# A change to a kernel

A Trainium2 kernel in raw Bass. Each change is traced through the code before it is run; then its result is given, and at the end why.

## The inputs

From the reference program:

~~~python
D_MODEL = 2048
BATCH = 1
SEQ = 256
DEPTH = 1
GRID_W = 64
CTX_LEN = 256
EPS = 1e-6
F32 = jnp.float32
SSD_D_INNER = 2048
SSD_HEADDIM = 64
SSD_HEADS = SSD_D_INNER // SSD_HEADDIM
SSD_GROUPS = 4
SSD_STATE = 128
SSD_CHUNK = 128
SSD_CONV = 5
SSD_GN = SSD_GROUPS * SSD_STATE
SSD_XBC = SSD_D_INNER + 2 * SSD_GN
HY_WIDTH = 2048
HY_ORDER = 2
HY_SHORT = 3
HY_EMB = 33
HY_BANDS = (HY_EMB - 1) // 2
HY_FILTER_HIDDEN = 64
HY_DECAY_TARGET = 1e-2
HY_FAST_DECAY_PCT = 0.3
HY_SLOW_DECAY_PCT = 1.5
N_BRANCH = 2
COL_Z = 0
COL_XBC = COL_Z + SSD_D_INNER
COL_DT = COL_XBC + SSD_XBC
COL_HY = COL_DT + 2 * SSD_HEADS
COL_GATE = COL_HY + (HY_ORDER + 1) * HY_WIDTH
IN_COLS = COL_GATE + N_BRANCH * D_MODEL
MOE_GROUPS = 4
MOE_PER_GROUP = 4
MOE_EXPERTS = MOE_GROUPS * MOE_PER_GROUP
MOE_HIDDEN = 512
MOE_TOPK = 2
kernel_name = 'hybrid_ssd_hyena_hmoe_dit_block'
~~~

The reference program's inputs, by name, type and shape:

~~~text
x: float32 [1, 256, 2048]
c: float32 [1, 2048]
ctx: float32 [1, 256, 2048]
c_ctx: float32 [2048]
ada_w: float32 [1, 2048, 12288]
ada_b: float32 [1, 12288]
norm1_g: float32 [1, 2048]
w_in: float32 [1, 2048, 15424]
ssd_conv_w: float32 [1, 5, 3072]
ssd_conv_b: float32 [1, 3072]
ssd_dt_bias: float32 [1, 2, 32]
ssd_a_log: float32 [1, 2, 32]
ssd_d: float32 [1, 32]
ssd_norm_g: float32 [1, 2048]
w_ssd_out: float32 [1, 2048, 2048]
hy_conv_w: float32 [1, 3, 6144]
hy_conv_b: float32 [1, 6144]
hy_f_w1: float32 [1, 33, 64]
hy_f_b1: float32 [1, 64]
hy_f_freq1: float32 [1, 64]
hy_f_w2: float32 [1, 64, 64]
hy_f_b2: float32 [1, 64]
hy_f_freq2: float32 [1, 64]
hy_f_w3: float32 [1, 64, 8192]
hy_bias: float32 [1, 2, 2048]
w_hy_out: float32 [1, 2048, 2048]
gate_b: float32 [1, 4096]
w_o: float32 [1, 2048, 2048]
norm2_g: float32 [1, 2048]
moe_w_rg: float32 [1, 2048, 4]
moe_b_rg: float32 [1, 4]
moe_w_re: float32 [1, 2048, 16]
moe_b_re: float32 [1, 16]
moe_w_gate: float32 [1, 16, 2048, 512]
moe_w_up: float32 [1, 16, 2048, 512]
moe_w_down: float32 [1, 16, 512, 2048]
final_g: float32 [2048]
~~~

## The kernel

This version passes the check below. Parts that the changes do not touch are left out, as marked.

~~~python
import math
from contextlib import ExitStack
import numpy as np
import concourse.bass as bass
from concourse import mybir
F32 = mybir.dt.float32
F32R = mybir.dt.float32r
ACT = mybir.ActivationFunctionType
ALU = mybir.AluOpType
AX_X = mybir.AxisListType.X
ds = bass.ds
P = 128
D = 2048
L = 256
KT = D // P
TT = L // P
GRID_W = 64
ROWS = L // GRID_W
EPS = 1e-6
HEADS, HDIM, GROUPS, STATE, CONV = 32, 64, 4, 128, 5
GH = HEADS // GROUPS
GC = GH * HDIM
# ... lines 23 to 25 left out
COL_DT = COL_XBC + XBC
COL_HY = COL_DT + 2 * HEADS
HY_SHORT = 3
COL_GATE = COL_HY + 3 * D
FILT, EMB = 64, 33
EXPERTS, PER, HID = 16, 4, 512
MG = EXPERTS // PER
SUB = 1024
RAW, HL = 8, 4
# ... lines 35 to 42 left out
VEC_AT, _n = {}, 0
for _name, _rows in VEC_ROWS:
    VEC_AT[_name] = _n
# ... lines 46 to 68 left out
    at = L / 2 - 0.5 - n
# ... lines 70 to 83 left out
        self.sem, self.base, self.i, self.per, self.local = sem, 0, None, 0, 0
    def inc(self, ins):
        ins.then_inc(self.sem, 1)
        self.local += 1
        return self.at()
    def at(self, back=0):
        n = self.base + self.local - back
        return n if self.i is None else self.i * self.per + n
    def own(self, eng, ins):
        eng.wait_ge(self.sem, self.inc(ins))
    def enter(self, i, per, start=0):
        self.base, self.local, self.i, self.per = self.base + self.local - start * per, 0, i, per
    def leave(self, end):
        assert self.local == self.per, (self.local, self.per)
        self.base, self.local, self.i = self.base + end * self.per, 0, None
class Box:
    pass
# ... lines 101 to 104 left out
        self.k, self.done = k, 0
        self.full = [sem(f"raw_full{s}") for s in range(RAW)]
        self.slots_free = sem("slots_free")
        self.w_used, self.hi_ready, self.lo_ready = sem("w_used"), sem("hi_ready"), sem("lo_ready")
        self.base = 0
    def slot(self, j, a):
        return self.k.raw[:, j % RAW, :].rearrange("p (a n) -> p a n", a=a)
    def hi(self, j, a):
        return self.k.w_hi[:, j % HL, :].rearrange("p (a n) -> p a n", a=a)
    def lo(self, j, a):
        return self.k.w_lo[:, j % HL, :].rearrange("p (a n) -> p a n", a=a)
# ... lines 116 to 120 left out
        base = self.base if used is self.lo_ready else 0
# ... lines 122 to 137 left out
    def split_hi(self, act, i, per, j):
        self.wait_full(act, i, per, j)
        act.wait_ge(self.w_used, i * per + (j + 1 + self.base))
        act.activation(self.k.w_hi[:, j % HL, :], self.k.raw[:, j % RAW, :], ACT.Copy).then_inc(self.hi_ready, 1)
    def split_lo(self, dve, i, per, j):
        dve.wait_ge(self.hi_ready, i * per + (j + 1 + self.base))
        dve.tensor_tensor(self.k.w_lo[:, j % HL, :], self.k.raw[:, j % RAW, :],
                          self.k.w_hi[:, j % HL, :].bitcast(F32), ALU.subtract).then_inc(self.lo_ready, 1)
def mm3(pe, out, lhs, rhs, start, stop):
    pe.matmul(out, lhs[0], rhs[0], start=start, stop=False)
    pe.matmul(out, lhs[0], rhs[1], start=False, stop=False)
    return pe.matmul(out, lhs[1], rhs[0], start=False, stop=stop)
def build(nc, io, consts):
    ctx = ExitStack()
    with ctx:
# ... lines 153 to 155 left out
        def place(name, shape, dt=F32, at=None):
            size = -(-4 * int(np.prod(shape[1:])) // 32) * 32
            where = addr[0] if at is None else at
            t = nc.alloc_sbuf_tensor_at(name, list(shape), dt, offset=where)
            assert where + size <= end, (name, where + size - end)
            if at is None:
                addr[0] += size
            k.where[name] = (where, where + size)
            return t
# ... lines 165 to 168 left out
        def sems(phase, *names):
            return [sem(f"{phase}_{n}") for n in names]
        k.where = {}
        k.pool_turn = sem("pool_turn")
        k.own = Steps(sem("dve_own"))
        k.psum = [ctx.enter_context(nc.psum_tensor(f"bank{b}", [P, 512], F32)) for b in range(8)]
# ... lines 175 to 177 left out
        k.h_hi = place("h_hi", [P, 2, KT, L], F32R)
        k.h_lo = place("h_lo", [P, 2, KT, L], F32R)
        k.tri = place("tri", [P, 6, P])
        k.ident, k.upper, k.lower, k.below, k.above, k.ones = (k.tri[:, n, :] for n in range(6))
        k.vcol = place("vcol", [P, VEC_SLOTS * P])
# ... lines 183 to 187 left out
        st = Stream(k, sem)
        def vec(name, tile, of=None):
            c = VEC_AT[name] + tile
            return k.vcol[:, c:c + 1] if of is None else k.vcol[of, c:c + 1]
        ada_w = wview(io["ada_w"][0])
        w_in = wview(io["w_in"][0])
# ... lines 194 to 210 left out
        def z_src(i, j):
            return row_src(w_in, 0, GC, i, j)
# ... lines 213 to 221 left out
        full = place("p1_full", [P, 4, 512], at=k.where["p1_toks"][0])
# ... lines 223 to 225 left out
        (s.in_rows, s.in_c, s.in_tok, s.in_small, s.colT, s.cols, s.cact, s.raw_used, s.mrow, s.mT, s.mod, s.act, s.h1mm, s.h1arg, s.hm, s.tokT, s.xt, s.fulls, s.hi, s.lo, s.norm) = sems(
            "p1", "in_rows", "in_c", "in_tok", "in_small", "colT", "cols", "cact", "raw_used", "mrow", "mT", "mod", "act",
            "h1mm", "h1arg", "hm", "tokT", "xt", "fulls", "hi", "lo", "norm")
# ... lines 229 to 422 left out
            def _(sp):
                sp.dma_start(wdt[:], w_in[:, :, COL_DT:COL_HY]).then_inc(s.wdt, 16)
                st.feed(sp, 6, 8, xbc_src, st.lo_ready, lambda j: ada_src(2, j))
                sp.wait_ge(s.wdt, 16)
            @block.gpsimd
            def _(pool):
                pool.memset(pad[:], 0.0).then_inc(s.zeroed, 1)
# ... lines 430 to 447 left out
                def turn(i, p):
                    pe.wait_ge(s.silud, i * 4 + 2 * p + 4)
                    pe.wait_ge(s.tok_copied, i * 4 + 2 * p + 2)
                    for c in range(2):
                        for t in range(4):
                            tr = pe.transpose(k.psum[4 + 2 * p + c][:, t * P:(t + 1) * P],
                                              k.xbc_act[:, 2 * p + c, t * P:(t + 1) * P], k.ident)
                        tr.then_inc(s.turned, 1)
# ... lines 456 to 567 left out
        ch, cl = k.where["h_hi"][0] + 4 * KT * L, k.where["h_lo"][0] + 4 * KT * L
# ... lines 569 to 592 left out
        brow = place("p3_brow", [P, 512], at=after("p3_arow"))
# ... lines 594 to 603 left out
        with nc.Block() as block:
            @block.sync
            def _(sp):
                sp.dma_start(bc[:, 0:2, :], io["ssd_dt_bias"].rearrange("a b h -> a (b h)")[0]
                             .partition_broadcast(P).rearrange("p (b h) -> p b h", b=2)).then_inc(s.bc, 16)
                sp.dma_start(bc[:, 2:4, :], io["ssd_a_log"].rearrange("a b h -> a (b h)")[0]
                             .partition_broadcast(P).rearrange("p (b h) -> p b h", b=2)).then_inc(s.bc, 16)
                sp.dma_start(bc[:, 4, :], io["ssd_d"][0].partition_broadcast(P)).then_inc(s.bc, 16)
                st.feed(sp, GROUPS, 32, lambda i, j: ada_src(i + 2, j), s.ada_used, lambda j: z_src(0, j))
# ... lines 613 to 770 left out
            def _(dve):
# ... lines 772 to 814 left out
                with dve.Fori(0, GROUPS) as g:
# ... lines 816 to 887 left out
                    dve.sem_inc(s.ydone, 1)
                    own.leave(GROUPS)
        st.done += 128
        k.ys_hi = place("ys_hi", [P, KT, L], F32R, at=free)
        k.ys_lo = place("ys_lo", [P, KT, L], F32R, at=after("ys_hi"))
        low = after("ys_lo")
        gz = place("p4_gz", [P, TT, GC], at=low)
# ... lines 895 to 905 stand in the diff
                    return w_in[:, 4 * j:4 * j + 4, ds(i * 256 + COL_GATE + half * D, 256)]
# ... lines 907 to 1030 stand in the diff
            s = Box()
            s.gated, s.merged = sems(
                f"p{phase}", "gated", "merged")
            with nc.Block() as block:
                @block.sync
                def _(sp):
                    st.feed(sp, 8, 8, src, st.lo_ready, following)
                @block.tensor
                def _(pe):
                    with pe.Fori(0, 8) as i:
                        for j in range(8):
# ... lines 1042 to 1046 left out
                            for c in range(2):
                                for kk in range(4):
# ... lines 1049 to 1051 left out
                                    cols = slice(c * P, (c + 1) * P)
# ... lines 1053 to 1057 left out
                def _(act):
                    act.sem_inc(s.gated, 1)
                    with act.Fori(0, 8) as i:
                        for j in range(8):
                            st.split_hi(act, i, 8, j)
                            if j == 7:
                                act.wait_ge(s.merged, i + 1)
                                for c in range(2):
                                    ins = act.activation(
                                        g[:, c, :], k.psum[c][:, 0:L], ACT.Sigmoid,
                                        bias=k.vcol[:, ds(i * 2 + (VEC_AT["gate_b"] + half * KT + c), 1)])
                                ins.then_inc(s.gated, 1)
                @block.vector
                def _(dve):
                    own = k.own
                    dve.sem_inc(s.merged, 1)
                    def merge(i):
# ... lines 1075 to 1088 left out
                    with dve.Fori(1, 8) as i:
# ... lines 1090 to 1093 left out
                        for j in range(4, 8):
                            st.split_lo(dve, i, 8, j)
                        own.leave(8)
# ... lines 1097 to 1159 stand in the diff
        decay = place("p6_decay", [P, 4, 512], at=after("p6_idft"))
        assert after("p6_decay") <= ch + 4 * KT * L
        brow = place("p6_brow", [1, 512], at=k.where["tri"][0] + 4 * P)
# ... lines 1163 to 1167 left out
        fold = place("p6_fold", [P, 4, 2, P], at=after("p6_x2"))
        tok = place("p6_tok", [P, 2, 512], at=after("p6_fold"))
        hs = place("p6_hs", [P, 4, 512], at=after("p6_tok"))
# ... lines 1171 to 1194 stand in the diff
                        pool.dma_start(w3[b * FILT:(b + 1) * FILT, :], w3_d[:, o, b, cols]).then_inc(s.w3, 16)
                    pool.dma_start(brow[:], io["hy_bias"][0, o:o + 1, cols]).then_inc(s.w3, 16)
                def load_decay(i):
                    pool.dma_start(decay[:], consts["decay"][:, :, i * 512:(i + 1) * 512]).then_inc(s.decay, 16)
                def fold_v(i):
# ... lines 1200 to 1203 left out
                    pool.tensor_tensor(fold[:, :, 1, :], v[:, :, 0:P], v[:, :, 255:127:-1],
                                       ALU.subtract).then_inc(s.folded, 1)
                def fold_z(i):
                    pool.wait_ge(s.z2, i + 1)
                    pool.wait_ge(s.turned, 2 * i + 1)
                    pool.tensor_tensor(fold[:, :, 0, :], x1[:, :, 0:P], x1[:, :, 255:127:-1], ALU.add)
                    pool.tensor_tensor(fold[:, :, 1, :], x1[:, :, 0:P], x1[:, :, 255:127:-1],
                                       ALU.subtract).then_inc(s.folded, 1)
# ... lines 1212 to 1228 stand in the diff
                pool.dma_start(spec[:], consts["spec"]).then_inc(s.tables, 16)
# ... lines 1230 to 1242 stand in the diff
                        fold_v(i)
# ... lines 1244 to 1255 stand in the diff
                                kt = 4 * q + kk
                                cols = slice(c * P, (c + 1) * P)
                                mm = mm3(pe, k.psum[2 * (b % 2) + c][:, 0:L],
                                         (st.hi(j, 4)[:, kk, cols], st.lo(j, 4)[:, kk, cols]),
# ... lines 1260 to 1265 stand in the diff
                    for m in range(4):
                        if m >= 2:
                            pe.wait_ge(s.hmul, 4 * n + m - 1)
                        f = slice((m % 2) * FILT, (m % 2 + 1) * FILT)
                        pe.matmul(k.psum[6 + m % 2][:], k.hmid[f, (m // 2) * P:(m // 2 + 1) * P], w3[f, :],
                                  start=True, stop=True).then_inc(s.hgen, 1)
# ... lines 1272 to 1285 left out
                def turn(n):
                    pe.wait_ge(s.folded, n + 1)
                    if n % 2 == 0 and n:
                        pe.wait_ge(s.full, n // 2)
                    for part in range(2):
                        for c in range(4):
                            tr = pe.transpose(k.psum[4 + part][:, c * P:(c + 1) * P], fold[:, c, part, :], k.ident)
                    tr.then_inc(s.turned, 1)
# ... lines 1294 to 1306 left out
                for i in range(5):
                    first, second = 2 * i - 2, 2 * i - 1
                    for pp in range(lanes(i)):
# ... lines 1310 to 1324 left out
                        if i < 4 and pp == 4:
                            filters(2 * i)
                            turn(2 * i)
                        if i < 4 and pp == 5:
# ... lines 1329 to 1337 stand in the diff
                        for c in range(2):
                            dst = pad[:, c, :].rearrange("p (r n) -> p r n", r=ROWS)[:, :, 2:2 + GRID_W]
                            ins = act.activation(dst, k.psum[2 * (b % 2) + c][:, 0:L]
                                                 .rearrange("p (r n) -> p r n", r=ROWS), ACT.Copy)
                    else:
                        g = b - 24
                        act.wait_ge(s.folded, 7)
# ... lines 1345 to 1351 stand in the diff
                def absolute(n):
                    act.wait_ge(s.hmul, 4 * n + 4)
                    act.activation(ktab[:], hs[:], ACT.Abs).then_inc(s.nabs, 1)
                def keep_spectrum(n):
                    for m in range(4):
                        act.wait_ge(s.kmm, 4 * n + m + 1)
                        act.activation(ktab[:, m, :], k.psum[6 + m % 2][:], ACT.Copy).then_inc(s.kcopy, 1)
                def keep_turned(n):
# ... lines 1360 to 1364 left out
                    ins.then_inc(s.tcopied, 1)
                def highs(i):
                    act.wait_ge(s.full, i + 1)
                    act.activation(k.ys_hi[:, 4 * i:4 * i + 4, :], x2[:], ACT.Copy).then_inc(s.hi, 1)
                for i in range(5):
                    first, second = 2 * i - 2, 2 * i - 1
# ... lines 1371 to 1380 stand in the diff
                            absolute(second)
                        if i and pp == 3:
# ... lines 1383 to 1389 left out
                            keep_turned(2 * i)
                copy_out(NB - 1)
# ... lines 1392 to 1400 stand in the diff
                    i, part, half = b // 6, b % 6 // 2, b % 2
                    dve.wait_ge(s.padded, b + 1)
# ... lines 1403 to 1419 left out
                    for t in (1, 2):
                        for c in range(2):
# ... lines 1422 to 1424 left out
                            if t == 1:
                                own.inc(ins)
# ... lines 1427 to 1433 stand in the diff
                        dve.wait_ge(s.decay, 16 * (n // 2) + 16)
                    if n:
                        dve.wait_ge(s.vmm, n)
                    for m in range(4):
                        dve.wait_ge(s.hgen, 4 * n + m + 1)
                        dve.tensor_tensor(hs[:, m, :], k.psum[6 + m % 2][:], decay[:, m, :],
                                          ALU.mult).then_inc(s.hmul, 1)
# ... lines 1441 to 1453 stand in the diff
                    kre, kim = [ktab[:, 0, :], ktab[:, 1, :]], [ktab[:, 2, :], ktab[:, 3, :]]
                    yre, yim = [hs[:, 0, :], hs[:, 1, :]], [hs[:, 2, :], hs[:, 3, :]]
# ... lines 1456 to 1477 left out
                def scaled(n, x):
# ... lines 1479 to 1483 left out
                def lows(i):
                    dve.wait_ge(s.hi, i + 1)
                    own.own(dve, dve.tensor_tensor(k.ys_lo[:, 4 * i:4 * i + 4, :], x2[:],
                                                   k.ys_hi[:, 4 * i:4 * i + 4, :].bitcast(F32), ALU.subtract))
                for i in range(5):
                    first, second = 2 * i - 2, 2 * i - 1
                    for pp in range(lanes(i)):
# ... lines 1491 to 1498 left out
                        if b > 24:
                            merge(b - 25)
# ... lines 1501 to 1519 stand in the diff
        gated_projection(7, 1, hyo_src, lambda j: wo_src(0, j))
        hh = k.where["h_hi"][0]
# ... lines 1522 to 1529 left out
        (s.in_b, s.hi, s.lo, s.read) = sems(
            "p9", "in_b", "hi", "lo", "read")
        with nc.Block() as block:
            @block.sync
            def _(sp):
                st.feed(sp, 4, 8, wo_src, st.lo_ready, None)
            @block.gpsimd
            def _(pool):
                for n, dst in enumerate((gt1, sh2, sc2, gt2)):
                    pool.dma_start(dst[:], k.ada_rows[n * D:(n + 1) * D].partition_broadcast(P)).then_inc(s.in_b, 16)
                    if n == 0:
                        pool.dma_start(k.x[:], io["x"][0].rearrange("(t p) d -> p t d", p=P)).then_inc(s.in_b, 16)
                pool.wait_ge(s.in_b, 80)
            @block.tensor
            def _(pe):
                with pe.Fori(0, 4) as i:
                    pe.wait_ge(s.read, i + 1)
                    for j in range(8):
                        pe.wait_ge(st.lo_ready, i * 8 + j + 1 + st.base)
                        pe.wait_ge(s.lo, j + 1)
                        for kk in range(2):
                            kt = 2 * j + kk
                            for t in range(TT):
                                tok = slice(t * P, (t + 1) * P)
# ... lines 1554 to 1557 left out
            def _(act):
                for j in range(8):
                    act.activation(k.ys_hi[:, 2 * j:2 * j + 2, :], k.merged[:, 2 * j:2 * j + 2, :],
                                   ACT.Copy).then_inc(s.hi, 1)
                    st.split_hi(act, 0, 8, j)
                with act.Fori(1, 4) as i:
                    for j in range(8):
                        st.split_hi(act, i, 8, j)
            @block.vector
            def _(dve):
                own = k.own
                dve.sem_inc(s.read, 1)
                def residual(i):
# ... lines 1571 to 1575 left out
                    for t in range(TT):
                        cols = k.x[:, t, ds(i * 512, 512)]
# ... lines 1578 to 1601 left out
        full = place("p10_full", [P, 4, L], at=after("p10_wr"))
# ... lines 1603 to 1615 left out
        first = nc.alloc_sbuf_tensor_at("first", [P, MG], mybir.dt.int32, offset=after("lcomb"))
        assert after("lcomb") + 4 * MG <= end
        k.macc = place("macc", [P, TT, D], at=k.where["h2"][0])
        squares = place("squares", [P, TT, D], at=hh)
# ... lines 1620 to 1660 left out
            def _(sp):
                sp.wait_ge(s.first, 1)
                base = [sp.value_load(first[0:1, q:q + 1], min_val=0, max_val=EXPERTS - PER) for q in range(MG)]
                for n in range(24 * EXPERTS):
                    if n >= RAW:
                        sp.wait_ge(st.lo_ready, n - RAW + 1 + st.base)
                    st.load(sp, n, expert_src(n, base))
                for t in range(TT):
                    sp.wait_ge(s.ready, t + 1)
                    sp.dma_start(io["out"][0, t * P:(t + 1) * P, :], k.x[:, t, :]).then_inc(s.stored, 16)
                sp.wait_ge(s.stored, 16 * TT)
# ... lines 1672 to 1735 left out
                def project(e, slab, q, bank):
                    n = slab(e, q)
                    pe.wait_ge(st.lo_ready, n + 1 + st.base)
                    for kk in range(2):
                        kt = 2 * q + kk
                        for t in range(tiles_of(e)):
                            mm = mm3(pe, k.psum[bank + t][:], acts(e, kt, t),
                                     (st.hi(n, 2)[:, kk, :], st.lo(n, 2)[:, kk, :]), kt == 0, kt == KT - 1)
                    mm.then_inc(st.w_used, 1)
# ... lines 1745 to 2070 left out
def kernel(**inputs):
# ... lines 2072 to 2075 left out
    for name, value in inputs.items():
# ... lines 2077 to 2080 left out
        io[name] = nc.dram_tensor("in_" + name, a.shape, F32, kind="ExternalInput").ap()
# ... lines 2082 to 2084 left out
    io["out"] = nc.dram_tensor("out", (1, L, D), F32, kind="ExternalOutput").ap()
# ... lines 2086 to 2088 left out
~~~

## The check

Each version is built for the chip and then run in the instruction-level simulator with its race detector on. The run must end, and the outputs must be finite and agree with the reference within bounds. A version can fail by a data race, a semaphore race, a deadlock, NaN or inf, wrong values, a read of memory that it has not written, or a refusal by the build. The simulator fills memory that was never written with NaN and refuses most reads of bytes that still belong to an earlier tile. The race detector takes semaphore waits and drains, with what follows from them, as order. Queue order serves between TensorE's matmuls and transposes, except in the row-tile case below; on another engine it does not order a compute instruction's write after an earlier compute instruction's read, whatever the distance. It also counts as data races, when nothing orders them, two engines on one PSUM bank and 32-partition quadrant, reads included; two matmuls from different row tiles of one tiling mode into one bank and quadrant; and two Pool instructions in which different Q7 cores both read or both write the same 16 partitions, the cores being counted from each operand's start partition. A wait on an engine's compute instruction covers its earlier compute instructions. Most reads of SBUF or PSUM bytes last written under another tensor's name are refused, padding included.

## Change 1, to the kernel above

~~~diff
--- before.py
+++ after.py
@@ -895,11 +895,10 @@
         sq = place("p4_sq", [P, GC], at=after("p4_gz"))
         full4 = place("p4_full", [P, 4, L], at=after("p4_sq"))
         nrm = place("p4_nrm", [P, 8], at=after("p4_full"))
-        s = Box()
-        (s.gate, s.yz, s.sq, s.ms, s.root, s.scaled, s.turned, s.full, s.hi,
-         s.lo) = sems(
-            "p4", "gate", "yz", "sq", "ms", "root", "scaled", "turned", "full",
-            "hi", "lo")
+        k.merged = place("merged", [P, KT, L], at=cl)
+        z = Box()
+        (z.gate, z.yz, z.sq, z.ms, z.root, z.scaled, z.turned, z.full, z.hi, z.lo, z.sig, z.kept, z.kept0) = sems(
+            "p4", "gate", "yz", "sq", "ms", "root", "scaled", "turned", "full", "hi", "lo", "sig", "kept", "kept0")
         def gate_out_src(half, w_out):
             def src(i, j):
                 if j < 4:
@@ -907,124 +906,27 @@
                 return w_out[:, 4 * (j - 4):4 * (j - 4) + 4, ds(i * 256, 256)]
             return src
         w_ssd = wview(io["w_ssd_out"][0])
-        def ssd_out_src(i, j):
-            return w_ssd[:, 4 * (j % 4):4 * (j % 4) + 4, ds(i * 512 + (j // 4) * 256, 256)]
+        def gate_src(g, q):
+            return w_in[:, 4 * q:4 * q + 4, ds(g * 256 + COL_GATE, 256)]
+        def ssd_out_src(b, q):
+            return w_ssd[:, 4 * q:4 * q + 4, b * 256:(b + 1) * 256]
+        def hy_src(j):
+            i, part, b = j // 24, j % 24 // 8, j % 8
+            return w_in[:, 4 * (b % 4):4 * (b % 4) + 4, ds(i * 512 + COL_HY + part * D + (b // 4) * 256, 256)]
+        GATE0, OUT0, HY0, GATE1 = 32, 36, 68, 164
+        def out_step(n):
+            return ((0, 0), (0, 1), (0, 2), (1, 0), (1, 1), (1, 2), (0, 3), (1, 3))[n] if n < 8 else (n // 4, n % 4)
+        def branch_src(i, n):
+            if n < GATE0:
+                return z_src(n // 8, n % 8)
+            if n < OUT0:
+                return gate_src(0, n - GATE0)
+            if n < HY0:
+                return ssd_out_src(*out_step(n - OUT0))
+            if n < GATE1:
+                return hy_src(n - HY0)
+            return gate_src(1 + (n - GATE1) // 4, n % 4)
         hyo_src = gate_out_src(1, wview(io["w_hy_out"][0]))
-        with nc.Block() as block:
-            @block.sync
-            def _(sp):
-                st.feed(sp, GROUPS, 8, z_src, st.lo_ready, lambda j: ssd_out_src(0, j))
-            @block.tensor
-            def _(pe):
-                def project(i):
-                    pe.wait_ge(s.gate, i + 1)
-                    for j in range(8):
-                        pe.wait_ge(st.lo_ready, i * 8 + j + 1 + st.base)
-                        for kk in range(2):
-                            kt = 2 * j + kk
-                            for t in range(TT):
-                                tok = slice(t * P, (t + 1) * P)
-                                mm = mm3(pe, k.psum[t][:], (k.h_hi[:, 0, kt, tok], k.h_lo[:, 0, kt, tok]),
-                                         (st.hi(j, 2)[:, kk, :], st.lo(j, 2)[:, kk, :]), kt == 0, kt == KT - 1)
-                        mm.then_inc(st.w_used, 1)
-                def turn(i):
-                    pe.wait_ge(s.scaled, i + 1)
-                    pe.wait_ge(s.full, i + 1)
-                    for c in range(4):
-                        for t in range(TT):
-                            tr = pe.transpose(k.psum[2 + c // 2][:, (c % 2) * L + t * P:(c % 2) * L + (t + 1) * P],
-                                              gz[:, t, c * P:(c + 1) * P], k.ident)
-                    tr.then_inc(s.turned, 1)
-                project(0)
-                with pe.Fori(1, GROUPS) as i:
-                    project(i)
-                    turn(i - 1)
-                turn(GROUPS - 1)
-            @block.scalar
-            def _(act):
-                act.sem_inc(s.gate, 1)
-                def gate(i):
-                    act.wait_ge(st.w_used, i * 8 + 8 + HL + st.base)
-                    act.wait_ge(s.turned, i + 1)
-                    for t in range(TT):
-                        ins = act.activation(gz[:, t, :], k.psum[t][:], ACT.Silu)
-                    ins.then_inc(s.gate, 1)
-                def squares(i):
-                    act.wait_ge(s.yz, i + 1)
-                    for t in range(TT):
-                        if t == 1:
-                            act.wait_ge(s.sq, i * 2 + 1)
-                        act.activation(sq[:], gz[:, t, :], ACT.Square, accum_out=nrm[:, t:t + 1]).then_inc(s.sq, 1)
-                def root(i):
-                    act.wait_ge(s.ms, i + 1)
-                    act.activation(nrm[:, 4:6], nrm[:, 2:4], ACT.Sqrt).then_inc(s.root, 1)
-                def highs(i):
-                    act.wait_ge(s.full, i + 2)
-                    act.wait_ge(s.lo, i + 1)
-                    act.activation(k.ys_hi[:, ds(i * 4, 4), :], full4[:], ACT.Copy).then_inc(s.hi, 1)
-                for j in range(8):
-                    st.split_hi(act, 0, 8, j)
-                with act.Fori(1, GROUPS) as i:
-                    for j in range(4):
-                        st.split_hi(act, i, 8, j)
-                    gate(i - 1)
-                    st.split_hi(act, i, 8, 4)
-                    squares(i - 1)
-                    st.split_hi(act, i, 8, 5)
-                    root(i - 1)
-                    for j in (6, 7):
-                        st.split_hi(act, i, 8, j)
-                    highs(i - 1)
-                gate(GROUPS - 1)
-                squares(GROUPS - 1)
-                root(GROUPS - 1)
-                highs(GROUPS - 1)
-            @block.vector
-            def _(dve):
-                own = k.own
-                dve.sem_inc(s.turned, 1)
-                dve.sem_inc(s.full, 1)
-                dve.sem_inc(s.lo, 1)
-                def gated(i):
-                    dve.wait_ge(s.gate, i + 2)
-                    dve.tensor_tensor(gz[:], gz[:], k.y[:, :, ds(i * GC, GC)], ALU.mult).then_inc(s.yz, 1)
-                def norm(i):
-                    dve.wait_ge(s.sq, i * 2 + 2)
-                    dve.tensor_scalar(nrm[:, 2:4], nrm[:, 0:2], 1.0 / GC, EPS, ALU.mult, ALU.add).then_inc(s.ms, 1)
-                    dve.wait_ge(s.root, i + 1)
-                    own.own(dve, dve.reciprocal(nrm[:, 6:8], nrm[:, 4:6]))
-                    for t in range(TT):
-                        ins = dve.tensor_scalar(gz[:, t, :], gz[:, t, :], nrm[:, 6 + t:7 + t], None, ALU.mult)
-                    ins.then_inc(s.scaled, 1)
-                def lows(i):
-                    dve.wait_ge(s.turned, i + 2)
-                    for c in range(4):
-                        ins = dve.tensor_scalar(full4[:, c, :], k.psum[2 + c // 2][:, (c % 2) * L:(c % 2) * L + L],
-                                                k.vcol[:, ds(i * 4 + (VEC_AT["ssd_norm_g"] + c), 1)], None, ALU.mult)
-                    ins.then_inc(s.full, 1)
-                    dve.wait_ge(s.hi, i + 1)
-                    dve.tensor_tensor(k.ys_lo[:, ds(i * 4, 4), :], full4[:],
-                                      k.ys_hi[:, ds(i * 4, 4), :].bitcast(F32), ALU.subtract).then_inc(s.lo, 1)
-                for j in range(8):
-                    st.split_lo(dve, 0, 8, j)
-                with dve.Fori(1, GROUPS) as i:
-                    own.enter(i, 1, 1)
-                    for j in range(4):
-                        st.split_lo(dve, i, 8, j)
-                    gated(i - 1)
-                    for j in (4, 5):
-                        st.split_lo(dve, i, 8, j)
-                    norm(i - 1)
-                    for j in (6, 7):
-                        st.split_lo(dve, i, 8, j)
-                    lows(i - 1)
-                    own.leave(GROUPS)
-                gated(GROUPS - 1)
-                norm(GROUPS - 1)
-                lows(GROUPS - 1)
-        st.done += 32
-        st.base += 32
-        k.merged = place("merged", [P, KT, L], at=cl)
         def gated_projection(phase, half, src, following):
             g = place(f"p{phase}_g", [P, 2, L], at=low)
             prod = place(f"p{phase}_prod", [P, 2, L], at=after(f"p{phase}_g"))
@@ -1097,63 +999,6 @@
                     merge(7)
             st.done += 64
             st.base += 64
-        def hy_src(j):
-            i, part, b = j // 24, j % 24 // 8, j % 8
-            return w_in[:, 4 * (b % 4):4 * (b % 4) + 4, ds(i * 512 + COL_HY + part * D + (b // 4) * 256, 256)]
-        def hy_gate_src(i, j):
-            if j < 96:
-                return hy_src(j)
-            g, q = (j - 96) // 4, j % 4
-            return w_in[:, 4 * q:4 * q + 4, ds(g * 256 + COL_GATE, 256)]
-        s = Box()
-        (s.merged,) = sems("p5", "merged")
-        with nc.Block() as block:
-            @block.sync
-            def _(sp):
-                st.feed(sp, 4, 8, ssd_out_src, st.lo_ready, lambda j: hy_src(j))
-            @block.tensor
-            def _(pe):
-                with pe.Fori(0, 4) as i:
-                    for j in range(8):
-                        half = j // 4
-                        if j % 4 == 0:
-                            pe.wait_ge(s.merged, i * 2 + half + 1)
-                        pe.wait_ge(st.lo_ready, i * 8 + j + 1 + st.base)
-                        for c in range(2):
-                            for kk in range(4):
-                                kt = 4 * (j % 4) + kk
-                                cols = slice(c * P, (c + 1) * P)
-                                mm = mm3(pe, k.psum[2 * half + c][:, 0:L],
-                                         (st.hi(j, 4)[:, kk, cols], st.lo(j, 4)[:, kk, cols]),
-                                         (k.ys_hi[:, kt, :], k.ys_lo[:, kt, :]), kt == 0, kt == KT - 1)
-                        mm.then_inc(st.w_used, 1)
-            @block.scalar
-            def _(act):
-                act.sem_inc(s.merged, 2)
-                def keep(i, half):
-                    act.wait_ge(st.w_used, i * 8 + 4 * half + 4 + HL + st.base)
-                    for c in range(2):
-                        ins = act.activation(k.merged[:, ds(i * 4 + 2 * half + c, 1), :],
-                                             k.psum[2 * half + c][:, 0:L].unsqueeze(1), ACT.Copy)
-                    ins.then_inc(s.merged, 1)
-                for j in range(8):
-                    st.split_hi(act, 0, 8, j)
-                with act.Fori(1, 4) as i:
-                    for j in range(4):
-                        st.split_hi(act, i, 8, j)
-                    keep(i - 1, 0)
-                    for j in range(4, 8):
-                        st.split_hi(act, i, 8, j)
-                    keep(i - 1, 1)
-                keep(3, 0)
-                keep(3, 1)
-            @block.vector
-            def _(dve):
-                with dve.Fori(0, 4) as i:
-                    for j in range(8):
-                        st.split_lo(dve, i, 8, j)
-        st.done += 32
-        st.base += 32
         fwd = place("p6_fwd", [P, 4, P], at=ch)
         spec = place("p6_spec", [P, 4, P], at=after("p6_fwd"))
         idft = place("p6_idft", [P, 4, L], at=after("p6_spec"))
@@ -1171,24 +1016,27 @@
         ktab = place("p6_ktab", [P, 4, 512], at=after("p6_hs"))
         s = Box()
         (s.zeroed, s.tables, s.w3, s.decay, s.padded, s.conved, s.folded, s.turned,
-         s.tcopied, s.hgen, s.hmul, s.nabs, s.nadd, s.nsum, s.bias, s.bfly, s.kmm, s.kcopy, s.umm, s.prod, s.vmm,
+         s.tcopied, s.hgen, s.hmul, s.nabs, s.nadd, s.nsum, s.bfly, s.kmm, s.kcopy, s.umm, s.prod, s.vmm,
          s.z2, s.full, s.hi, s.merged, s.pool) = sems(
             "p6", "zeroed", "tables", "w3", "decay", "padded", "conved", "folded",
-            "turned", "tcopied", "hgen", "hmul", "nabs", "nadd", "nsum", "bias", "bfly", "kmm", "kcopy", "umm", "prod",
+            "turned", "tcopied", "hgen", "hmul", "nabs", "nadd", "nsum", "bfly", "kmm", "kcopy", "umm", "prod",
             "vmm", "z2", "full", "hi", "merged", "pool")
         w3_d = io["hy_f_w3"][0].rearrange("f (o b n) -> f o b n", o=2, b=2)
         LEAD = (CONV - HY_SHORT) // 2
-        NB = 32
+        NB = 31
         def lanes(i):
-            return 6 if i < 4 else 8
+            return 6 if i < 4 else 7
         with nc.Block() as block:
             @block.sync
             def _(sp):
-                st.feed(sp, 1, 128, hy_gate_src, st.lo_ready, lambda j: hyo_src(0, j))
+                st.feed(sp, 1, 192, branch_src, st.lo_ready, lambda j: hyo_src(0, j))
             @block.gpsimd
             def _(pool):
+                pool.wait_ge(z.lo, GROUPS)
                 pool.memset(pad[:], 0.0).then_inc(s.zeroed, 1)
                 def load_filter(n):
+                    if n:
+                        pool.wait_ge(s.bfly, n)
                     o = n % 2
                     cols = slice((n // 2) * 512, (n // 2) * 512 + 512)
                     for b in range(2):
@@ -1212,17 +1060,8 @@
                 def absolute_sum(n):
                     pool.wait_ge(s.nabs, n + 1)
                     pool.tensor_tensor(ktab[:, 0:2, :], ktab[:, 0:2, :], ktab[:, 2:4, :], ALU.add).then_inc(s.pool, 1)
-                    pool.wait_ge(s.pool, 2 * n + 1)
+                    pool.wait_ge(s.pool, n + 1)
                     pool.tensor_tensor(ktab[:, 0, :], ktab[:, 0, :], ktab[:, 1, :], ALU.add).then_inc(s.nadd, 1)
-                def butterfly(n):
-                    pool.wait_ge(s.bias, n + 1)
-                    pool.tensor_tensor(ktab[:, 0:2, :], hs[:, 0::2, :], hs[:, 1::2, :], ALU.add)
-                    pool.tensor_tensor(ktab[:, 2:4, :], hs[:, 0::2, :], hs[:, 1::2, :],
-                                       ALU.subtract).then_inc(s.pool, 1)
-                    pool.wait_ge(s.pool, 2 * n + 2)
-                    pool.tensor_tensor(hs[:, 0::3, :], ktab[:, 0::2, :], ktab[:, 1::2, :], ALU.add)
-                    pool.tensor_tensor(hs[:, 1:3, :], ktab[:, 0::2, :], ktab[:, 1::2, :],
-                                       ALU.subtract).then_inc(s.bfly, 1)
                 load_filter(0)
                 load_decay(0)
                 pool.dma_start(fwd[:], consts["fwd"]).then_inc(s.tables, 16)
@@ -1230,13 +1069,11 @@
                 pool.dma_start(idft[:], consts["idft"]).then_inc(s.tables, 16)
                 for i in range(5):
                     if i:
-                        butterfly(2 * i - 2)
                         load_filter(2 * i - 1)
                         fold_z(i - 1)
                         absolute_sum(2 * i - 1)
                         if i < 4:
                             load_decay(i)
-                        butterfly(2 * i - 1)
                     if i < 4:
                         if i:
                             load_filter(2 * i)
@@ -1244,12 +1081,67 @@
                         absolute_sum(2 * i)
             @block.tensor
             def _(pe):
+                def z_round(i):
+                    if i >= 2:
+                        pe.wait_ge(z.gate, i - 1)
+                    for j in range(8):
+                        n = 8 * i + j
+                        pe.wait_ge(st.lo_ready, n + 1 + st.base)
+                        for kk in range(2):
+                            kt = 2 * j + kk
+                            for t in range(TT):
+                                tok_ = slice(t * P, (t + 1) * P)
+                                mm = mm3(pe, k.psum[4 * (i % 2) + t][:], (k.h_hi[:, 0, kt, tok_], k.h_lo[:, 0, kt, tok_]),
+                                         (st.hi(n, 2)[:, kk, :], st.lo(n, 2)[:, kk, :]), kt == 0, kt == KT - 1)
+                        mm.then_inc(st.w_used, 1)
+                def z_turn(i):
+                    pe.wait_ge(z.scaled, i + 1)
+                    if i:
+                        pe.wait_ge(z.full, i)
+                    for c in range(4):
+                        for t in range(TT):
+                            tr = pe.transpose(k.psum[2 + c // 2][:, (c % 2) * L + t * P:(c % 2) * L + (t + 1) * P],
+                                              gz[:, t, c * P:(c + 1) * P], k.ident)
+                    tr.then_inc(z.turned, 1)
+                def quarter(n, q, banks, a):
+                    pe.wait_ge(st.lo_ready, n + 1 + st.base)
+                    for c in range(2):
+                        for kk in range(4):
+                            kt = 4 * q + kk
+                            cols = slice(c * P, (c + 1) * P)
+                            mm = mm3(pe, k.psum[banks + c][:, 0:L],
+                                     (st.hi(n, 4)[:, kk, cols], st.lo(n, 4)[:, kk, cols]),
+                                     (a[0][:, kt, :], a[1][:, kt, :]), kt == 0, kt == KT - 1)
+                    mm.then_inc(st.w_used, 1)
+                def out_slab(n):
+                    b, q = out_step(n)
+                    if b < 2 and q == 0:
+                        pe.wait_ge(z.gate, GROUPS)
+                    if b == 2 and q == 0:
+                        pe.wait_ge(z.kept0, 1)
+                    if b > 2 and q == 0:
+                        pe.wait_ge(z.kept, b - 2)
+                    if b < 2:
+                        pe.wait_ge(z.lo, q + 1)
+                    quarter(OUT0 + n, q, 4 + 2 * (b % 2), (k.ys_hi, k.ys_lo))
+                z_round(0)
+                for i in range(1, GROUPS):
+                    z_round(i)
+                    z_turn(i - 1)
+                pe.wait_ge(z.gate, GROUPS - 1)
+                for q in range(4):
+                    quarter(GATE0 + q, q, 0, (k.h_hi[:, 0], k.h_lo[:, 0]))
+                for n in range(32):
+                    out_slab(n)
+                    if n == 2:
+                        z_turn(GROUPS - 1)
+                pe.wait_ge(z.sig, 1)
                 pe.wait_ge(s.tables, 48)
                 def project(b):
                     if b >= 2:
                         pe.wait_ge(s.padded, b - 1)
                     for q in range(4):
-                        j = 4 * b + q
+                        j = HY0 + 4 * b + q
                         pe.wait_ge(st.lo_ready, j + 1 + st.base)
                         for c in range(2):
                             for kk in range(4):
@@ -1260,6 +1152,8 @@
                                          (k.h_hi[:, 0, kt, :], k.h_lo[:, 0, kt, :]), kt == 0, kt == KT - 1)
                         mm.then_inc(st.w_used, 1)
                 def filters(n):
+                    if n == 0:
+                        pe.wait_ge(z.kept, 7)
                     pe.wait_ge(s.w3, 48 * n + 48)
                     if n:
                         pe.wait_ge(s.prod, n)
@@ -1329,9 +1223,58 @@
                             norms(2 * i)
             @block.scalar
             def _(act):
+                def gate(i):
+                    act.wait_ge(st.w_used, 8 * i + 8 + HL + st.base)
+                    if i:
+                        act.wait_ge(z.turned, i)
+                    for t in range(TT):
+                        ins = act.activation(gz[:, t, :], k.psum[4 * (i % 2) + t][:], ACT.Silu)
+                    ins.then_inc(z.gate, 1)
+                def squares(i):
+                    act.wait_ge(z.yz, i + 1)
+                    for t in range(TT):
+                        if t == 1:
+                            act.wait_ge(z.sq, i * 2 + 1)
+                        act.activation(sq[:], gz[:, t, :], ACT.Square, accum_out=nrm[:, t:t + 1]).then_inc(z.sq, 1)
+                def root(i):
+                    act.wait_ge(z.ms, i + 1)
+                    act.activation(nrm[:, 4:6], nrm[:, 2:4], ACT.Sqrt).then_inc(z.root, 1)
+                def z_highs(i):
+                    act.wait_ge(z.full, i + 1)
+                    act.activation(k.ys_hi[:, 4 * i:4 * i + 4, :], full4[:], ACT.Copy).then_inc(z.hi, 1)
+                def first_gate():
+                    act.wait_ge(st.w_used, GATE0 + 4 + HL + st.base)
+                    for c in range(2):
+                        bias = VEC_AT["gate_b"] + c
+                        ins = act.activation(k.merged[:, c, :], k.psum[c][:, 0:L], ACT.Sigmoid,
+                                             bias=k.vcol[:, bias:bias + 1])
+                    ins.then_inc(z.sig, 1)
+                def keep(b):
+                    act.wait_ge(st.w_used, OUT0 + (8 if b == 1 else 4 * b + 4) + HL + st.base)
+                    for c in range(2):
+                        ins = act.activation(k.merged[:, 2 * b + c, :], k.psum[4 + 2 * (b % 2) + c][:, 0:L], ACT.Copy)
+                    ins.then_inc(z.kept, 1)
+                for n in range(HY0):
+                    st.split_hi(act, 0, 192, n)
+                    i = n // 8
+                    if n <= 38:
+                        if 2 <= i and n % 8 == 1:
+                            z_highs(i - 2)
+                        if i and n % 8 == 3:
+                            gate(i - 1)
+                        if i and n % 8 == 4:
+                            squares(i - 1)
+                        if i and n % 8 == 5:
+                            root(i - 1)
+                    if n == 39:
+                        first_gate()
+                    if n == 41:
+                        z_highs(GROUPS - 1)
+                    if n >= 46 and n % 4 == 2:
+                        keep((n - 42) // 4)
                 act.wait_ge(s.zeroed, 1)
                 def copy_out(b):
-                    act.wait_ge(st.w_used, 4 * b + 4 + HL + st.base)
+                    act.wait_ge(st.w_used, HY0 + 4 * b + 4 + HL + st.base)
                     if b < 24:
                         if b:
                             act.wait_ge(s.conved, b)
@@ -1345,7 +1288,7 @@
                         if g >= 2:
                             act.wait_ge(s.merged, g - 1)
                         for c in range(2):
-                            bias = VEC_AT["gate_b"] + 2 * g + c
+                            bias = VEC_AT["gate_b"] + 2 * (g + 1) + c
                             ins = act.activation(v[:, 2 * (g % 2) + c, :], k.psum[2 * (b % 2) + c][:, 0:L], ACT.Sigmoid,
                                                  bias=k.vcol[:, bias:bias + 1])
                     ins.then_inc(s.padded, 1)
@@ -1371,10 +1314,12 @@
                     for pp in range(lanes(i)):
                         b = 6 * i + pp
                         for q in range(3):
-                            st.split_hi(act, 0, 128, 4 * b + q)
+                            st.split_hi(act, 0, 192, HY0 + 4 * b + q)
                         if b:
                             copy_out(b - 1)
-                        st.split_hi(act, 0, 128, 4 * b + 3)
+                        else:
+                            keep(7)
+                        st.split_hi(act, 0, 192, HY0 + 4 * b + 3)
                         if i and pp == 1:
                             keep_spectrum(first)
                         if i and pp == 2:
@@ -1392,9 +1337,51 @@
             @block.vector
             def _(dve):
                 own = k.own
+                def gated(i):
+                    dve.wait_ge(z.gate, i + 1)
+                    dve.tensor_tensor(gz[:], gz[:], k.y[:, :, i * GC:(i + 1) * GC], ALU.mult).then_inc(z.yz, 1)
+                def norm(i):
+                    dve.wait_ge(z.sq, i * 2 + 2)
+                    dve.tensor_scalar(nrm[:, 2:4], nrm[:, 0:2], 1.0 / GC, EPS, ALU.mult, ALU.add).then_inc(z.ms, 1)
+                    dve.wait_ge(z.root, i + 1)
+                    own.own(dve, dve.reciprocal(nrm[:, 6:8], nrm[:, 4:6]))
+                    for t in range(TT):
+                        ins = dve.tensor_scalar(gz[:, t, :], gz[:, t, :], nrm[:, 6 + t:7 + t], None, ALU.mult)
+                    ins.then_inc(z.scaled, 1)
+                def z_lows(i):
+                    dve.wait_ge(z.turned, i + 1)
+                    if i:
+                        dve.wait_ge(z.lo, i)
+                    for c in range(4):
+                        ins = dve.tensor_scalar(full4[:, c, :], k.psum[2 + c // 2][:, (c % 2) * L:(c % 2) * L + L],
+                                                vec("ssd_norm_g", 4 * i + c), None, ALU.mult)
+                    ins.then_inc(z.full, 1)
+                    dve.wait_ge(z.hi, i + 1)
+                    dve.tensor_tensor(k.ys_lo[:, 4 * i:4 * i + 4, :], full4[:],
+                                      k.ys_hi[:, 4 * i:4 * i + 4, :].bitcast(F32), ALU.subtract).then_inc(z.lo, 1)
+                def first_out():
+                    dve.wait_ge(z.sig, 1)
+                    dve.wait_ge(st.w_used, OUT0 + 7 + HL + st.base)
+                    for c in range(2):
+                        ins = dve.tensor_tensor(k.merged[:, c, :], k.merged[:, c, :], k.psum[4 + c][:, 0:L], ALU.mult)
+                    ins.then_inc(z.kept0, 1)
+                for n in range(HY0):
+                    st.split_lo(dve, 0, 192, n)
+                    i = n // 8
+                    if n <= 38:
+                        if 2 <= i and n % 8 == 1:
+                            z_lows(i - 2)
+                        if i and n % 8 == 3:
+                            gated(i - 1)
+                        if i and n % 8 == 5:
+                            norm(i - 1)
+                    if n == 41:
+                        z_lows(GROUPS - 1)
+                    if n == 45:
+                        first_out()
                 def splits(b):
                     for q in range(4):
-                        st.split_lo(dve, 0, 128, 4 * b + q)
+                        st.split_lo(dve, 0, 192, HY0 + 4 * b + q)
                 def rows_of(a):
                     return a.rearrange("p (r n) -> p r n", r=ROWS)
                 def conv(b):
@@ -1427,7 +1414,7 @@
                     ins.then_inc(s.conved, 1)
                 def merge(g):
                     dve.wait_ge(s.padded, 24 + g + 1)
-                    m = k.merged[:, 2 * g:2 * g + 2, :]
+                    m = k.merged[:, 2 * g + 2:2 * g + 4, :]
                     dve.tensor_tensor(m, m, v[:, 2 * (g % 2):2 * (g % 2) + 2, :], ALU.mult).then_inc(s.merged, 1)
                 def decayed(n):
                     if n % 2 == 0:
@@ -1441,13 +1428,17 @@
                 def inv_norm(n, c):
                     at = 40 + 4 * (n % 2) + c
                     return k.small[:, at:at + 1]
-                def bias(n):
+                def taps(n):
                     dve.wait_ge(s.nsum, n + 1)
                     own.inc(dve.tensor_tensor(brow[:], brow[:], k.psum[6][0:1, :], ALU.mult))
                     at = 40 + 4 * (n % 2)
                     own.inc(dve.reciprocal(k.small[:, at:at + 4], k.psum[7][:, 0:4]))
                     dve.wait_ge(own.sem, own.at())
-                    dve.tensor_tensor(hs[0:1, 0, :], hs[0:1, 0, :], brow[:], ALU.add).then_inc(s.bias, 1)
+                    own.own(dve, dve.tensor_tensor(hs[0:1, 0, :], hs[0:1, 0, :], brow[:], ALU.add))
+                    own.inc(dve.tensor_tensor(ktab[:, 0:2, :], hs[:, 0::2, :], hs[:, 1::2, :], ALU.add))
+                    own.own(dve, dve.tensor_tensor(ktab[:, 2:4, :], hs[:, 0::2, :], hs[:, 1::2, :], ALU.subtract))
+                    dve.tensor_tensor(hs[:, 0::3, :], ktab[:, 0::2, :], ktab[:, 1::2, :], ALU.add)
+                    dve.tensor_tensor(hs[:, 1:3, :], ktab[:, 0::2, :], ktab[:, 1::2, :], ALU.subtract).then_inc(s.bfly, 1)
                 def product(n):
                     dve.wait_ge(s.umm, n + 1)
                     re, im = [k.psum[4][:], k.psum[5][:]], [k.psum[6][:], k.psum[7][:]]
@@ -1501,19 +1492,19 @@
                         elif b:
                             conv(b - 1)
                         if i and pp == 0:
-                            bias(first)
+                            taps(first)
                         if i and pp == 1:
                             product(first)
                         if i and pp == 2:
                             scaled(first, x1).then_inc(s.z2, 1)
                             decayed(second)
                         if i and pp == 3:
-                            bias(second)
+                            taps(second)
                         if i and pp == 4:
                             product(second)
-                merge(7)
-        st.done += 128
-        st.base += 128
+                merge(6)
+        st.done += 192
+        st.base += 192
         w_o = wview(io["w_o"][0])
         def wo_src(i, j):
             return row_src(w_o, 0, 512, i, j)
~~~

### Trace

1. Hunks in order.
 - H1: `k.merged` at `cl` is placed before the block. Box `z` replaces p4's `s`, with 13 semaphores for 10.
 - H2: new slab map `branch_src`; the p4 block goes.
 - H3: the p5 block and `hy_gate_src` go.
 - H4: `s.bias` is dropped, `NB` is 31, `lanes(4)` is 7, and the feed is 192 slabs. Pool waits on `z.lo`, and `load_filter` waits on `s.bfly`.
 - H5: `s.pool` counts n+1; Pool `butterfly` goes.
 - H6: PE gets `z_round`, `z_turn`, `quarter` and `out_slab`, on banks 0-7.
 - H7: ACT gets the z chain, `first_gate` and `keep`.
 - H8: DVE gets the z chain, `first_out` and `taps`; `merge` shifts by one pair.

2. Slab map. z is 0..31, gate 0 is 32..35, out 36..67, hy 68..163 (96 slabs), and gates 1..7 are 164..191 (28). The total 192 equals the old 32+32+128, so `st.done` and `st.base` end where they did. The preceding feed prefetches `z_src(0, j)` for 8 slabs, which is `branch_src` 0..7. Slabs 36..43 follow `out_step`: (0,0..2), (1,0..2), (0,3), (1,3). PE uses the same function.

3. Meaning of `w_used`. `split_hi(n)` waits for n+1+base, and other waits add HL, so it needs slab n-4 consumed. `gate(i-1)` at n=8i+3 needs slab 8i-1 consumed, exactly what that split already needed.

4. Can the z chain lock? First trip: at n=11 ACT does `gate(0)` and DVE `gated(0)`; at 12 `squares(0)`; at 13 `root(0)` with `norm(0)`. The split at 13 needs only slab 9. PE reaches `z_turn(0)` after slab 15. At n=17 `z_lows(0)` waits turned 1, sets full 1, then waits hi 1 from ACT's `z_highs(0)` at 17. Last trip: `gate(3)` at 35 waits turned 3, given after slab 31. `norm(3)` is at 37, and `z_turn(3)` comes after slab 38. `z_lows(3)` at 41 gives `z.lo` 4, which slab 42 awaits; splits up to 41 need only slab 37. The chain runs.

5. WAR within the z chain. `gz` is rewritten by `gate(i)` after `z.turned` i, which follows scaled, sq and yz. `full4` is rewritten after `z.lo` i; ACT's read is covered by the preceding `z.hi` wait. Is `nrm[:, 6:8]` rewritten over an unordered earlier DVE read? `z_lows(m-1)` runs before `norm(m)` and waits turned m, which follows scaled m, so that read is ordered. `nrm[:, 2:4]` is guarded by `z.root`. `sq` t=0 of the next group follows turned, which follows both earlier Squares.

6. Banks before the out projection. Rounds use 0,1 / 4,5 / 0,1 / 4,5; round 2 waits gate 1 and round 3 waits gate 2. Gate quarters on 0,1 wait `z.gate` 3, after `gate(2)` read them. `out_slab(0)` on 4,5 waits gate 4. Banks 6,7 have no earlier user in this block. Turns on 2,3 wait `z.full` i. Interleaved accumulation for b=0 and b=1 lies in distinct banks, and `z_turn(3)` writes 2,3, so no open group's bits are cleared.

7. Banks 4..7 afterwards. `first_out` waits `OUT0 + 7 + HL`, meaning slab 42, which is (0,3). b=2 waits `z.kept0`. Does `z.kept` line up without a `keep(0)`? `keep(1)` makes it 1; b=3 waits 1 (banks 6,7), b=4 waits 2 (`keep(2)`, banks 4,5), b=7 waits 5 (`keep(5)`). Keeps fall at n=46,50,...,66 for b=1..6, and `keep(7)` comes inside lane 0. `keep(2)` at n=50 awaits slab 47; slab 44 awaits DVE n=45, whose split needs slab 41. No cycle.

8. Entry to hyena. `project(0)` writes 0,1 after `pe.wait_ge(z.sig, 1)`. `project(1)` writes 2,3, whose DVE reader precedes `z.lo` 4, already awaited by PE. `filters(0)` waits kept 7, covering banks 6,7, and 4,5 for the `turn(0)` queued behind it.

9. Memory handover. The p6 placements at 1163 to 1167 are left out. Any overlap with gz, sq, full4 or nrm is covered: Pool waits `z.lo` 4 before its memset and DMAs, ACT waits `s.zeroed`, and DVE's `conv` waits `s.padded` behind it. `idft`, `fwd`, `spec` and `decay` at `ch` follow the same Pool wait. `k.merged` at `cl` is first written at n=39, after `squares(3)` awaited yz 4; even if `k.y` lay there, its last read is done. `brow` covers tri rows 1..4, while the transposes use row 0. `highs(0)` rewrites `ys_hi` after `keep(7)` saw slab 67 consumed.

10. Removed Pool butterfly. `taps` repeats its arithmetic. Sums into `ktab[:, 0:2]` and `[:, 2:4]` are ordered after the hs row add by `own.own`, and the second `own.own` covers both before hs is overwritten. Pool's and PE's use of `ktab` precedes `s.nsum`: abs, add, `s.nadd`, matmul. Operands are SBUF tensors from partition 0. `s.bfly` sits on DVE's last instruction. `absolute_sum` now makes one `s.pool` increment per n, so `n + 1` is right.

11. Did losing Pool's `butterfly` expose `brow` or `w3`? `load_filter(n)` has `pool.wait_ge(s.bfly, n)`; bfly n follows `taps(n-1)`, hence the nsum before it and that filter's matmuls. For i=1: load 1 awaits taps(0) at lane 0, fold_z awaits z2 at lane 2, abs(1) feeds nsum for taps(1) at lane 3, and load 2 awaits bfly 2. That order progresses; PE's lines for nsum are left out.

12. Tail. b=24..30 carry slabs 164..191 and gates 1..7. ACT bias is `2 * (g + 1) + c`, and merge touches pairs 2g+2..2g+3. In-loop merges are 0..5, then `merge(6)` waits padded 31, given by `copy_out(30)`. Pair 0 was gated in `first_out`, with one PSUM input. Lane 7 is gone; groups 1..3 have only lanes 0..5, so their recurring work fits seven lanes, though some lines are left out.

13. Build. Semaphores change by +3, -1, -1, net one; the total is not visible. New placements add no space. `k.h_hi[:, 0]` then `[:, kt, :]` is a plain view.

14. Weighing: no fault follows from the printed lines. The riskiest new access is `quarter` writing banks 4..7 beside `first_out` and `keep`; `pe.wait_ge(z.kept0, 1)` and `pe.wait_ge(z.kept, b - 2)` close it. The forecast is a pass, with the remaining doubt in hidden placements and lane code.

Verdict before the run: it passes the check (chance of passing: 86 in 100).

### Result

The version passed the check. It also gave the right result on a Trainium2 chip.

## Why change 1 passed

A near version deadlocked:

~~~text
DeadlockException: Deadlock detected!
simulate(): machine quiescent with 22 timeline(s) still parked — deadlock:
  core 0 I-10789: parked on SemWait { wait: SyncWait { sync_type: semaphore, id: 192, ant_name: Some("p6_hgen"), wait_mode: sem_ge_imm, wait_value: Some(1), wait_reg: None }, receive_overhead_ns: 7 }
  core 0 I-4257: parked on SemWait { wait: SyncWait { sync_type: semaphore, id: 113, ant_name: Some("lo_ready"), wait_mode: sem_ge_imm, wait_value: Some(141), wait_reg: None }, receive_overhead_ns: 0 }
[cut]
~~~

From that version to this one:

~~~diff
--- before.py
+++ after.py
@@ -1271,6 +1271,6 @@
                     if n == 41:
                         z_highs(GROUPS - 1)
-                    if n >= 47 and n % 4 == 2:
-                        keep((n - 46) // 4)
+                    if n >= 46 and n % 4 == 2:
+                        keep((n - 42) // 4)
                 act.wait_ge(s.zeroed, 1)
                 def copy_out(b):
@@ -1318,4 +1318,6 @@
                         if b:
                             copy_out(b - 1)
+                        else:
+                            keep(7)
                         st.split_hi(act, 0, 192, HY0 + 4 * b + 3)
                         if i and pp == 1:
~~~

The easiest place to break was the count of `z.kept`. `filters(0)` holds PE at `pe.wait_ge(z.kept, 7)`, and `keep` raises the semaphore once per call. This version calls `keep((n - 42) // 4)` at n = 46, 50, 54, 58, 62 and 66, for pairs 1 to 6. The `else` branch of lane 0 then calls `keep(7)`, making seven.

The near version called `keep((n - 46) // 4)` under `n >= 47`. That ran at n = 50, 54, 58, 62 and 66, for pairs 1 to 5, and never again. Five satisfies every `pe.wait_ge(z.kept, b - 2)`, whose largest value is 5 at b = 7, but not 7. PE therefore stops before the first filter matmul, and nothing raises `s.hgen`. The message shows a wait on `p6_hgen` for 1, which is the value `decayed(0)` asks for on VectorE. The wait on `lo_ready` for 141 is likely a consequence; its engine and the base in that value are not printed.

The deciding rule comes from the code: a wait for 7 needs seven increments, and each must be reachable without the filter matmuls. Here `keep(7)` waits only for slab 67, which PE consumes before `filters(0)`.

The trace in hindsight. The forecast was right. Step 7 decided it: it listed the keeps at n = 46 to 66 for b = 1 to 6, placed `keep(7)` in lane 0, and matched them with PE's waits up to 5. Step 8 used the wait for 7 as bank protection. Together they cover the count on which the near version stopped, though the trace never stated seven increments against 7 as a deadlock test.

Step 9 left the placements unseen, steps 11 and 12 rested partly on left-out PE and lane lines, and step 13 left the semaphore total open. The passing build and run settle these for this version.

To carry over. When a merged block moves semaphore increments from a loop into unrolled, index-conditioned calls, list every call with its index and compare the total with the largest wait, including a wait placed in a later phase such as `filters(0)`.
